# A change to a kernel

A Trainium2 kernel in raw Bass. Each change is traced through the code before it is run; then its result is given, and at the end why.

## The inputs

From the reference program:

~~~python
D_MODEL = 1024
BATCH = 1
SEQ = 256
DEPTH = 2
A_HEADS = 4
A_DK = 128
A_DV = 256
A_QK = A_HEADS * A_DK
A_V = A_HEADS * A_DV
GATE_SOFT_CAP = 15.0
B_HEADS = 8
B_DK = 128
B_DV = 128
B_WIDTH = B_HEADS * B_DK
CONV_K = 4
CHUNK = 64
D_FF = ((8 * D_MODEL // 3 + 255) // 256) * 256
DEEPNORM_ALPHA = (2.0 * DEPTH) ** 0.25
DEEPNORM_BETA = (8.0 * DEPTH) ** -0.25
LN_EPS = 1e-5
RMS_EPS = 1e-6
IN_SIZES = (A_QK, A_QK, A_V, A_V, A_HEADS, A_HEADS, 3 * B_WIDTH, B_WIDTH, B_HEADS, B_HEADS, D_MODEL, D_MODEL)
N_IN = sum(IN_SIZES)
SPLIT_POINTS = tuple(int(v) for v in np.cumsum(IN_SIZES)[:-1])
HEAD_DIM = 64
D_RNN = D_MODEL // 2
H_RNN = D_RNN // HEAD_DIM
RNN_BLOCK = D_RNN // H_RNN
CONV_W = 4
RG_C = 8.0
H_FOX = (D_MODEL // 2) // HEAD_DIM
FOX_W = H_FOX * HEAD_DIM
H_SB = D_MODEL // HEAD_DIM
SB_W = H_SB * HEAD_DIM
D_FF_2 = 11 * D_MODEL // 4
Q_BLOCK = 128
N_EVEN = (DEPTH + 1) // 2
N_ODD = DEPTH // 2
HY_IN = 2 * D_RNN + 3 * FOX_W + H_FOX
HY_MIX = D_RNN + FOX_W
def setup_inputs(seed=0):
    out = dict(first_inputs(seed))
    for name, value in second_inputs(seed + 1).items():
        if name != "x":
            out[name + "_2"] = value
    return out
def setup_inputs(seed=0):
    import zlib
    import numpy as np
    out = dict(_drawn_inputs(seed))
    spreads = {}
    factors = {'b_igate': 8.0,
     'g_mlstm_norm': 49.804,
     'g_gdn_norm': 8.0,
     'rg_conv_b_2': 3.22,
     'rg_gate_b_2': 23.084,
     'fox_qk_norm_2': 4.15}
    for name, (base, spread) in spreads.items():
        noise = np.random.default_rng([zlib.crc32(name.encode()), seed]).standard_normal(out[name].shape)
        drawn = base * np.exp(spread * noise) if base else spread * noise
        out[name] = jnp.asarray(drawn.astype(out[name].dtype))
    for name, factor in factors.items():
        out[name] = (out[name] * factor).astype(out[name].dtype)
    return out
~~~

## The kernel

This version passes the check below. Parts that the changes do not touch are left out, as marked.

~~~python
import math
from contextlib import ExitStack
import numpy as np
import concourse.bass as bass
from concourse import mybir
F32 = mybir.dt.float32
F32R = mybir.dt.float32r
ALU = mybir.AluOpType
ACT = mybir.ActivationFunctionType
AX = mybir.AxisListType
P = 128
DEPTH = 2
D = 1024
S = 256
TT = S // P
KT = D // P
D_FF = 2816
FPAIRS = D_FF // (2 * P)
UNIT = 2048
RING = 3
# ... lines 21 to 31 left out
BRANCH_UNITS = 8
ZB_UNITS = 4
OUT_UNITS = 4
MIX1_UNITS = QKV_UNITS + QKA_UNITS + VA_UNITS + OA_UNITS + BRANCH_UNITS + ZB_UNITS + BRANCH_UNITS + OUT_UNITS
FFN_UNITS = 3 * FPAIRS
# ... lines 37 to 42 left out
class Chain:
    def __init__(self, engine, sem):
        self.engine, self.sem, self.n = engine, sem, 0
    def step(self, ins):
        ins.then_inc(self.sem, 1)
        self.n += 1
    def settle(self):
        self.engine.wait_ge(self.sem, self.n)
class Weights:
    def __init__(self, nc, enter, raw, hi, lo):
        self.nc, self.raw, self.hi, self.lo = nc, raw, hi, lo
        self.loaded = [enter(nc.semaphore(f"unit_loaded_{i}")) for i in range(RING)]
        self.hi_done = enter(nc.semaphore("unit_hi_done"))
        self.lo_done = enter(nc.semaphore("unit_lo_done"))
        self.used = enter(nc.semaphore("unit_used"))
        self.hi_next = self.lo_next = 0
    def sems(self):
        return [*self.loaded, self.hi_done, self.lo_done, self.used]
    def load(self, sp, src, u, turn=0):
        slot = u % RING
        if u >= RING:
            sp.wait_ge(self.lo_done, u - RING + 1 + RING * turn)
        sp.dma_start(self.raw[:, slot, :], src).then_inc(self.loaded[slot], 16)
    def split_hi(self, act, u, turn=0):
        slot = u % RING
        act.wait_ge(self.loaded[slot], 16 * (u // RING + 1) + 16 * turn)
        if u >= RING:
            act.wait_ge(self.used, u - RING + 1 + RING * turn)
        act.activation(self.hi[:, slot, :], self.raw[:, slot, :], ACT.Copy).then_inc(self.hi_done, 1)
    def split_lo(self, dve, u, turn=0):
        slot = u % RING
        dve.wait_ge(self.hi_done, u + 1 + RING * turn)
        dve.tensor_tensor(self.lo[:, slot, :], self.raw[:, slot, :], self.hi[:, slot, :].bitcast(F32),
                          ALU.subtract).then_inc(self.lo_done, 1)
    def hi_through(self, act, u):
        while self.hi_next <= u:
            self.split_hi(act, self.hi_next)
            self.hi_next += 1
    def lo_through(self, dve, u):
        while self.lo_next <= u:
            self.split_lo(dve, self.lo_next)
            self.lo_next += 1
    def pair(self, u, shape, *index):
        def view(t):
# ... lines 87 to 93 stand in the diff
            if not first:
# ... lines 95 to 113 stand in the diff
        pe.matmul(acc[:, b, :], zero[:, :], xT[0][:, 0:2, :].rearrange("p a b -> p (a b)"), start=True, stop=False, skip_group_check=True)
# ... lines 115 to 129 stand in the diff
                act.wait_ge(w.used, u + 3 + RING * turn if pair else u + 2)
            act.activation(hT_hi[:, f, :], h[:, f, :], ACT.Copy).then_inc(sem["hT_hi_done"], 1)
    w.hi_through(act, u0 + 2)
    hidden(u0, 0, 0)
    with act.Fori(0, FPAIRS - 2) as i:
        for j in range(3):
            w.split_hi(act, u0 + 3 + j, i)
# ... lines 137 to 150 stand in the diff
    w.lo_through(dve, u0 + 2)
    hidden(0, 0)
    with dve.Fori(0, FPAIRS - 2) as i:
        for j in range(3):
            w.split_lo(dve, u0 + 3 + j, i)
# ... lines 156 to 166 stand in the diff
        w.load(sp, up_w(i + 2, 0), u0 + 5, i)
    last = u0 + 3 * (FPAIRS - 1)
# ... lines 169 to 181 stand in the diff
        for half in range(2):
            cols = slice(half * 512, (half + 1) * 512)
            chain.step(dve.scalar_tensor_tensor(x[:, t, cols], x[:, t, cols], ALPHA, acc[:, 2 * t + half, :],
                                                ALU.mult, ALU.add))
    chain.settle()
    for t in range(TT):
        for half in range(2):
# ... lines 189 to 192 left out
    dve.wait_ge(sem["std_done"], 1)
# ... lines 194 to 203 left out
    for t in range(TT):
        dve.tensor_tensor(x[:, t, :], x[:, t, :], shift, ALU.add).then_inc(sem["x_normed"], 1)
def layer_norm_scalar(act, stats, eps, sem):
    mean_var, std, _, _ = stats
    act.wait_ge(sem["var_done"], TT)
    act.activation(std, mean_var[:, :, 1], ACT.Sqrt, bias=eps).then_inc(sem["std_done"], 1)
def transposed_scalar(act, ps, xT_hi, sem):
    for j in range(4):
        act.wait_ge(sem["xT_mm"], j + 1)
        act.activation(xT_hi[:, 2 * j:2 * j + 2, :].rearrange("p a b -> p (a b)"), ps[:, 4 + j, :], ACT.Copy)\
           .then_inc(sem["xT_hi_done"], 1)
def transposed_vector(dve, ps, xT, sem):
    for j in range(4):
        dve.wait_ge(sem["xT_hi_done"], j + 1)
        part = slice(2 * j, 2 * j + 2)
        dve.tensor_tensor(xT[1][:, part, :].rearrange("p a b -> p (a b)"), ps[:, 4 + j, :],
                          xT[0][:, part, :].rearrange("p a b -> p (a b)").bitcast(F32),
                          ALU.subtract).then_inc(sem["xT_ready"], 1)
NORM_SEMS = ["var_done", "std_done", "norm_rows", "x_normed", "xT_mm", "xT_hi_done", "xT_ready"]
FFN_SEMS = ["h_done", "hT_ready", "gate_done", "hT_hi_done", "acc_done"]
# ... lines 224 to 233 left out
def block_one(nc, a):
    with ExitStack() as ctx:
        enter = ctx.enter_context
        def sb(name, shape, dt=F32):
            return enter(nc.sbuf_tensor(name, shape, dt))
        ps = enter(nc.psum_tensor("ps", [P, 8, 512], F32))
# ... lines 240 to 242 left out
        xT = [sb(n, [P, KT, S], F32R) for n in ("xT_hi", "xT_lo")]
        abT = [sb(n, [P, KT, S], F32R) for n in ("abT_hi", "abT_lo")]
        hT = [sb(n, [P, 2, S], F32R) for n in ("hT_hi", "hT_lo")]
        wg = [sb(n, [P, KT, N_GATES], F32R) for n in ("wg_hi", "wg_lo")]
        zero = sb("zero", [P, P], F32R)
# ... lines 248 to 257 left out
        ident, tri, strict, ones = (cm[:, i * P:(i + 1) * P] for i in range(4))
# ... lines 259 to 276 left out
        g24, t8, li, z, zabs, sp = small(2, 24), small(2, 8), small(2, 4), small(2, 12), small(2, 12), small(2, 12)
# ... lines 278 to 290 left out
        junk = scratch[:, 1536:1792]
# ... lines 292 to 295 left out
        gate = scratch[:, 4608:5120].rearrange("p (f t) -> p f t", f=2)
# ... lines 297 to 299 left out
        acc = ps[:, 0:4, :]
        up_ps = ps[:, 4:6, :]
# ... lines 302 to 307 left out
        sem = {n: enter(nc.semaphore(n)) for n in MIX1_SEMS}
        norm1 = {n: enter(nc.semaphore(f"{n}_1")) for n in NORM_SEMS}
        norm2 = {n: enter(nc.semaphore(f"{n}_2")) for n in NORM_SEMS + FFN_SEMS}
        steps = {n: enter(nc.semaphore(f"{n}_steps")) for n in ("scalar", "vector")}
# ... lines 312 to 316 left out
        U_BB = U_ZB + ZB_UNITS
        U_OUT = U_BB + BRANCH_UNITS
        U_FFN = U_OUT + OUT_UNITS
        assert U_FFN == MIX1_UNITS and U_FFN % RING == 0
        intro = {n: enter(nc.semaphore(f"intro_{n}")) for n in ["loaded", "x_normed", "xT_mm", "xT_hi_done", "xT_ready"]}
# ... lines 322 to 336 stand in the diff
            @block.vector
            def _(dve):
                transposed_vector(dve, ps, xT, intro)
        end_stage(nc, intro.values())
        with nc.Fori(0, DEPTH) as layer:
            with nc.Block() as block:
                @block.sync
                def _(sp_):
# ... lines 345 to 358 left out
                    for name, dst in (("ln1_g", ln_gain), ("ln1_b", ln_shift)):
                        sp_.dma_start(dst, a[name][bass.ds(layer, 1)].rearrange("l n -> (l n)").partition_broadcast(P))\
                           .then_inc(norm1["norm_rows"], 16)
                    def up_w(pair, f):
                        return a["up"][bass.ds(layer, 1), bass.ds(pair, 1) if not isinstance(pair, int) else slice(pair, pair + 1), f]\
                            .rearrange("l a p n -> (l a p) n")
                    def down_w(pair):
# ... lines 366 to 373 left out
                def _(act):
# ... lines 375 to 386 left out
                            act.activation(sq[:, u % 2].rearrange("p a b -> p (a b)"), tiles, ACT.Square).then_inc(sem["sq_done"], 1)
# ... lines 388 to 441 left out
                    for hd in range(A_HEADS):
                        for t in range(TT):
# ... lines 444 to 446 left out
                            act.activation(junk, va[:, t, hd, 0:A_DV], ACT.Square,
                                           accum_out=rs4[:, t, hd:hd + 1]).then_inc(sem["ha_sq"], 1)
                    act.wait_ge(sem["ha_sq"], 8)
                    act.activation(rs4, rs4, ACT.Sqrt, bias=eps_rms, scale=1.0 / A_DV).then_inc(sem["ha_std"], 1)
                    def gate_tiles(u0, func, before):
                        for i in range(4):
# ... lines 453 to 459 left out
                            if n == 4:
                                act.wait_ge(w.used, U_ZB)
                            act.activation(abT[0][:, 2 * i:2 * i + 2, :].rearrange("p a b -> p (a b)"), abF[:, n % 2, :],
                                           ACT.Copy).then_inc(sem["ab_hi"], 1)
                    def branch_gates(u0, before):
                        for i in range(KT):
                            w.hi_through(act, u0 + i + 2)
                            act.wait_ge(w.used, u0 + i + 1)
# ... lines 468 to 475 left out
                    for j in range(4):
                        act.wait_ge(sem["yp_done"], KT + 2 * j + 2)
                        act.wait_ge(w.used, U_OUT)
                        act.activation(abT[0][:, 2 * j:2 * j + 2, :], yF[:, 2 * j:2 * j + 2, :], ACT.Copy)\
                           .then_inc(sem["yT_hi"], 1)
# ... lines 481 to 487 stand in the diff
                def _(pool):
# ... lines 489 to 492 left out
                    pool.memset(zero[:, :].bitcast(F32), 0.0).then_inc(sem["masks"], 1)
# ... lines 494 to 497 left out
                def _(dve):
# ... lines 499 to 711 left out
                    def gated_tiles(u0, before):
                        for i in range(4):
# ... lines 714 to 722 left out
                            part = [v[:, 2 * i:2 * i + 2, :].rearrange("p a b -> p (a b)") for v in abT]
                            dve.tensor_tensor(part[1], abF[:, n % 2, :], part[0].bitcast(F32), ALU.subtract)\
                               .then_inc(sem["ab_done"], 1)
                    def branch(u0, before):
                        for i in range(KT):
# ... lines 728 to 733 left out
                            else:
                                chain.step(dve.tensor_tensor(sg[:, n % 2, :], sg[:, n % 2, :], ps[:, i % 4, S:2 * S], ALU.mult))
                                chain.settle()
                                dve.tensor_tensor(yF[:, i, :], yF[:, i, :], sg[:, n % 2, :], ALU.add).then_inc(sem["yp_done"], 1)
# ... lines 738 to 741 left out
                    for j in range(4):
                        dve.wait_ge(sem["yT_hi"], j + 1)
                        part = slice(2 * j, 2 * j + 2)
                        dve.tensor_tensor(abT[1][:, part, :], yF[:, part, :], abT[0][:, part, :].bitcast(F32), ALU.subtract)\
                           .then_inc(sem["yT_done"], 1)
                    w.lo_through(dve, U_FFN)
# ... lines 748 to 755 stand in the diff
                def _(pe):
                    def tiles(u, bank, rhs):
# ... lines 758 to 762 left out
                        mm.then_inc(w.used, 1)
                    def group(u, banks, lhs):
                        for half in range(2):
                            pe.wait_ge(w.lo_done, u + half + 1)
# ... lines 767 to 772 left out
                            mm.then_inc(w.used, 1)
# ... lines 774 to 780 left out
                        pe.wait_ge(sem["sq_done"], u + 1)
# ... lines 782 to 904 left out
                    for i in range(KT):
# ... lines 906 to 910 left out
                        tiles(U_BB + i, i % 4, (xT, abT))
                    pe.wait_ge(sem["yp_done"], 2 * KT)
# ... lines 913 to 924 stand in the diff
D_RNN = 512
# ... lines 926 to 959 stand in the diff
                                     ALU.mult, ALU.add).then_inc(sem["x_added"], 1)
class Parts:
    pass
def split_tiles(pe, w, ps, u, bank, rhs):
    pe.wait_ge(w.lo_done, u + 1)
    for j in range(2):
        for k in range(KT):
            mm = split_matmul(pe, ps[:, bank, j * S:(j + 1) * S], w.pair(u, (16, P), j * KT + k, slice(None)),
                              (rhs[0][:, k, :], rhs[1][:, k, :]), k == 0, k == KT - 1)
    mm.then_inc(w.used, 1)
def split_group(pe, w, ps, u, banks, lhs):
    for half in range(2):
        pe.wait_ge(w.lo_done, u + half + 1)
# ... lines 973 to 978 left out
        mm.then_inc(w.used, 1)
def end_stage(nc, sems):
    numbers = sorted(s.num for s in sems)
    first = numbers[0]
    for n, after in zip(numbers, [*numbers[1:], None]):
        if after != n + 1:
# ... lines 985 to 1023 stand in the diff
    pe.matmul(p.ps[rows, bank, 0:S], v[:, 0, cols], weights[:, 0:S], start=True, stop=False, skip_group_check=True)
    return pe.matmul(p.ps[rows, bank, P:S], v[:, 1, cols], weights[:, S:384], start=False, stop=True,
                     skip_group_check=True)
HYBRID_SEMS = RMS_SEMS + [
    "params", "wf_hi", "wf_ready", "pads", "u_copied", "gelu_done", "xc_done", "gate_mm", "ri_done", "lam_abs", "lam_ln",
# ... lines 1029 to 1040 stand in the diff
        wf_raw = sb("wf_raw", [P, KT * FOX_HEADS])
# ... lines 1042 to 1058 left out
        ps, ident, tri, ones = p.ps, p.ident, p.tri, p.ones
# ... lines 1060 to 1064 left out
        mx, sums = sm[:, 136:152].rearrange("p (h t) -> p h t", t=TT), sm[:, 152:168].rearrange("p (h t) -> p h t", t=TT)
# ... lines 1066 to 1079 stand in the diff
                for g in range(2):
                    for b in range(8):
                        r = (b % 2) * HD
                        sp.dma_start(gw[r:r + HD, g, b // 2, r:r + HD], a["rg_gate_w_2"][0, g, b]).then_inc(sem["params"], 16)
# ... lines 1084 to 1091 stand in the diff
                pool.memset(gw[:, :, :, :], 0.0).then_inc(sem["pads"], 1)
                pool.memset(uc[:, :, 0:3], 0.0).then_inc(sem["pads"], 1)
                pool.memset(one, 1.0).then_inc(sem["pads"], 1)
# ... lines 1095 to 1114 stand in the diff
                    w.hi_through(act, U_QKV + 2 * i + 2)
                    act.wait_ge(w.used, U_QKV + 2 * i + 2)
# ... lines 1117 to 1125 left out
                act.activation(lam1, lam1, ACT.Ln, bias=one).then_inc(sem["lam_ln"], 1)
                act.activation(f2, f2, ACT.Ln, bias=one).then_inc(sem["lam_ln"], 1)
                for g in range(2):
                    for j in range(4):
                        act.wait_ge(sem["gate_mm"], 2 * g + j // 2 + 1)
                        act.activation(ri[:, g, j, :], ps[:, 2 * g + j // 2, (j % 2) * S:(j % 2 + 1) * S], ACT.Sigmoid,
                                       bias=gate_b[:, g, j:j + 1]).then_inc(sem["ri_done"], 1)
# ... lines 1133 to 1137 left out
                act.activation(th[:, :, :], th[:, :, :], ACT.Sqrt).then_inc(sem["root_done"], 1)
                act.wait_ge(sem["qk_ss"], 2)
                act.activation(qs, qs, ACT.Sqrt, bias=p.eps, scale=1.0 / HD).then_inc(sem["qk_std"], 1)
# ... lines 1141 to 1147 left out
                for hd in range(FOX_HEADS):
                    act.wait_ge(sem["max_done"], 2 * hd + 2)
                    for t in range(TT):
                        cols = slice(0, P) if t == 0 else slice(P, 384)
                        act.activation(zs[:, hd % 2, cols], zs[:, hd % 2, cols], ACT.Exp, bias=mx[:, hd, t:t + 1],
                                       accum_out=sums[:, hd, t:t + 1]).then_inc(sem["p_exp"], 1)
# ... lines 1154 to 1156 left out
                    act.activation(pT[:, hd % 2, :], ps[:, 4 + hd % 2, 0:384], ACT.Copy).then_inc(sem["pT_done"], 1)
# ... lines 1158 to 1174 stand in the diff
                        tap, src, dst = conv_w[:, c, j:j + 1], uc[:, c, j:j + S], xc[:, c, :]
                        if j == 0:
                            ins = dve.tensor_scalar(dst, src, tap, conv_b[:, c:c + 1], ALU.mult, ALU.add)
                        else:
                            ins = dve.scalar_tensor_tensor(dst, src, tap, dst, ALU.mult, ALU.add)
# ... lines 1180 to 1244 left out
                for t in range(TT):
                    for i in range(2):
                        part = qkv[:, t, i, :].rearrange("p (h d) -> p h d", d=HD)
# ... lines 1248 to 1253 left out
                for hd in range(FOX_HEADS):
# ... lines 1255 to 1269 left out
                    for t in range(TT):
                        part = z[:, 0:P] if t == 0 else z[:, P:384]
                        dve.tensor_scalar(part, part, sums[:, hd, t:t + 1], None, ALU.mult).then_inc(sem["p_done"], 1)
# ... lines 1273 to 1275 left out
                for j in range(4):
# ... lines 1277 to 1289 stand in the diff
                    for k in range(KT):
                        mm = split_matmul(pe, f_ps[:, t, :], (p.xT[0][:, k, t * P:(t + 1) * P], p.xT[1][:, k, t * P:(t + 1) * P]),
# ... lines 1292 to 1298 stand in the diff
                    elif i == 1:
# ... lines 1300 to 1302 left out
                    split_group(pe, w, ps, U_QKV + 2 * i, ((2 * i) % 4, (2 * i + 1) % 4), p.xT)
# ... lines 1304 to 1354 left out
                    heads_out(pe, p, hd, 6 + (hd // 2) % 2, qkv[:, :, 2, :], pT[:, hd % 2, :]).then_inc(sem["o_mm"], 1)
# ... lines 1356 to 1370 stand in the diff
        v = sb("sb_v", [P, TT, D])
        ln = sb("sb_ln", [P, 2, 384])
# ... lines 1373 to 1379 stand in the diff
        with nc.Block() as block:
# ... lines 1381 to 1396 stand in the diff
                    w.hi_through(act, U_V + 2 * i + 2)
                    act.wait_ge(w.used, U_V + 2 * i + 2)
# ... lines 1399 to 1404 stand in the diff
                        act.wait_ge(sem["sp_done"], hd - 1)
# ... lines 1406 to 1410 left out
                    act.activation(l, l, ACT.Ln, bias=p.one).then_inc(sem["ln_done"], 1)
# ... lines 1412 to 1418 left out
                for hd in range(SB_HEADS):
                    if hd + 1 < SB_HEADS:
                        softplus(hd + 1)
                    exponentials(hd)
# ... lines 1423 to 1434 stand in the diff
                    dve.wait_ge(sem["ln_done"], hd + 1)
# ... lines 1436 to 1454 left out
                for hd in range(SB_HEADS):
                    if hd + 1 < SB_HEADS:
                        softplus(hd + 1)
                    weights(hd)
# ... lines 1459 to 1476 stand in the diff
                def scores(hd):
                    rows = slice(HD * (hd % 2), HD * (hd % 2) + HD)
# ... lines 1479 to 1503 left out
                    heads_out(pe, p, hd, 4 + (hd // 2) % 2, v, wt[:, hd % 2, :]).then_inc(sem["o_mm"], 1)
# ... lines 1505 to 1511 stand in the diff
        def sb(name, shape, dt=F32):
            return enter(nc.sbuf_tensor(name, shape, dt))
        p = Parts()
        p.x = a["x_sb"]
        p.ps = enter(nc.psum_tensor("ps2", [P, 8, 512], F32))
        p.ring = (sb("raw2", [P, RING, UNIT]), sb("w2_hi", [P, RING, UNIT], F32R), sb("w2_lo", [P, RING, UNIT], F32R))
        p.xT = [sb(n, [P, KT, S], F32R) for n in ("x2T_hi", "x2T_lo")]
        p.hT = [sb(n, [P, 2, S], F32R) for n in ("h2T_hi", "h2T_lo")]
        p.zero = sb("zero2", [P, P], F32R)
        p.xn = sb("xn", [P, TT, D])
        p.junk = sb("junk2", [P, D])[:, :]
        p.gate, p.h = sb("gate2", [P, 2, S]), sb("h2", [P, 2, S])
        cm = sb("cm2", [P, a["masks2"].shape[1]])
        p.gain = sb("gain2", [P, KT])
        sm = sb("sm2", [P, 8])
        p.ss, p.std, p.eps, p.one = sm[:, 0:2], sm[:, 2:4], sm[:, 4:5], sm[:, 5:6]
        p.ident, p.tri, p.strict, p.ones, p.neg_from, p.neg_ones = (cm[:, i * P:(i + 1) * P] for i in range(6))
        p.causal = cm[:, 6 * P:8 * P]
        p.acc, p.up_ps = p.ps[:, 0:4, :], p.ps[:, 4:6, :]
        with ExitStack() as c2:
            loaded = c2.enter_context(nc.semaphore("constants2"))
            with nc.Block() as block:
# ... lines 1534 to 1538 left out
                def _(pool):
                    pool.memset(p.zero[:, :].bitcast(F32), 0.0)
# ... lines 1541 to 1552 stand in the diff
        a["x_sb"] = x
        block_one(nc, a)
        block_two(nc, a)
        with ExitStack() as c:
            stored = c.enter_context(nc.semaphore("stored"))
# ... lines 1558 to 1574 left out
def _masks():
# ... lines 1576 to 1583 left out
    ident, ones = np.eye(P), np.ones((P, P))
# ... lines 1585 to 1610 left out
    ffn = [_units_of_ffn(i["w_ffn_up"][l], i["w_ffn_down"][l]) for l in range(DEPTH)]
    ffn += [_units_of_ffn(i["ffn_w_in_2"][l, j], i["ffn_w_out_2"][l, j]) for l in range(DEPTH) for j in range(2)]
    hy = i["hy_w_in_2"][0]
    w2h = np.concatenate([_units_by_tiles(hy[:, 0:1024]), _units_by_groups(hy[:, 1024:2560]), _units_by_groups(i["hy_w_out_2"][0])])
    sbw = i["sb_w_qkv_2"][0]
    w2s = np.concatenate([_units_by_tiles(sbw[:, 0:2048]), _units_by_groups(sbw[:, 2048:]), _units_by_groups(i["sb_w_out_2"][0])])
# ... lines 1617 to 1644 left out
~~~

## The check

Each version is built for the chip and then run in the instruction-level simulator with its race detector on. The run must end, and the outputs must be finite and agree with the reference within bounds. A version can fail by a data race, a semaphore race, a deadlock, NaN or inf, wrong values, a read of memory that it has not written, or a refusal by the build. The simulator fills memory that was never written with NaN and refuses most reads of bytes that still belong to an earlier tile.

## Change 1, to the kernel above

~~~diff
--- before.py
+++ after.py
@@ -87,7 +87,7 @@
             v = t[:, u % RING, :].rearrange("p (a b) -> p a b", b=shape[1])
             return v[(slice(None), *index)]
         return view(self.hi), view(self.lo)
-def ffn_tensor(pe, w, u0, xT, hT, acc, up_ps, zero, sem):
+def ffn_tensor(pe, w, u0, xT, hT, acc, up_ps, zero, sem, xT_ready, xT_by_tile):
     def up(u, turn, first=False):
         for f in range(2):
             pe.wait_ge(w.lo_done, u + f + 1 + RING * turn)
@@ -95,19 +95,23 @@
                 pe.wait_ge(sem["h_done"], f + 1 + 2 * turn)
             for part in range(2):
                 for k in range(KT):
+                    if first and f == part == 0:
+                        pe.wait_ge(xT_ready, (k + 1) if xT_by_tile else k // 2 + 1)
                     mm = split_matmul(pe, up_ps[:, f, part * S:(part + 1) * S],
                                       w.pair(u + f, (16, P), part * KT + k, slice(None)),
                                       (xT[0][:, k, :], xT[1][:, k, :]), k == 0, k == KT - 1)
             mm.then_inc(w.used, 1)
-    def down(u, turn, pairs_before):
+    def down(u, turn, pairs_before, last=False):
         pe.wait_ge(w.lo_done, u + 1 + RING * turn)
         pe.wait_ge(sem["hT_ready"], pairs_before + 1 + turn)
-        for f in range(2):
-            for t in range(TT):
+        for t in range(TT):
+            for f in range(2):
                 for half in range(2):
                     mm = split_matmul(pe, acc[:, 2 * t + half, :],
                                       (hT[0][:, f, t * P:(t + 1) * P], hT[1][:, f, t * P:(t + 1) * P]),
-                                      w.pair(u, (4, 512), 2 * f + half, slice(None)), False, False)
+                                      w.pair(u, (4, 512), 2 * f + half, slice(None)), False, last and f == 1)
+            if last and t < TT - 1:
+                mm.then_inc(sem["acc_done"], 1)
         mm.then_inc(w.used, 1)
     up(u0, 0, first=True)
     for b in range(4):
@@ -115,15 +119,14 @@
     with pe.Fori(0, FPAIRS - 1) as i:
         up(u0 + 2, i)
         down(u0 + 4, i, 0)
-    down(u0 + 2 + 3 * (FPAIRS - 1), 0, FPAIRS - 1)
-    for b in range(4):
-        mm = pe.matmul(acc[:, b, :], zero[:, :], xT[0][:, 0:2, :].rearrange("p a b -> p (a b)"), start=False, stop=True, skip_group_check=True)
-    mm.then_inc(sem["acc_done"], 1)
-def ffn_scalar(act, w, u0, up_ps, gate, h, hT_hi, sem):
-    def hidden(u, pair, turn):
+    down(u0 + 2 + 3 * (FPAIRS - 1), 0, FPAIRS - 1, last=True)
+def ffn_scalar(act, w, u0, up_ps, gate, h, hT_hi, sem, ahead):
+    def hidden(u, pair, turn, ahead=0):
         for f in range(2):
             act.wait_ge(w.used, u + f + 1 + RING * turn)
             act.activation(gate[:, f, :], up_ps[:, f, 0:S], ACT.Silu).then_inc(sem["gate_done"], 1)
+        if ahead:
+            w.hi_through(act, u0 + FFN_UNITS)
         for f in range(2):
             act.wait_ge(sem["h_done"], 2 * pair + f + 1 + 2 * turn)
             if f == 0:
@@ -137,14 +140,18 @@
         hidden(u0 + 2, 1, i)
     w.hi_next = u0 + 3 * (FPAIRS - 1)
     w.hi_through(act, u0 + 3 * FPAIRS - 1)
-    hidden(u0 + 2 + 3 * (FPAIRS - 2), FPAIRS - 1, 0)
-def ffn_vector(dve, w, u0, up_ps, gate, h, hT, sem):
-    def hidden(pair, turn):
+    hidden(u0 + 2 + 3 * (FPAIRS - 2), FPAIRS - 1, 0, ahead)
+    if ahead:
+        w.hi_through(act, u0 + FFN_UNITS + 1)
+def ffn_vector(dve, w, u0, up_ps, gate, h, hT, sem, ahead):
+    def hidden(pair, turn, ahead=0):
         if pair:
             dve.wait_ge(sem["hT_ready"], pair + turn)
         for f in range(2):
             dve.wait_ge(sem["gate_done"], 2 * pair + f + 1 + 2 * turn)
             dve.tensor_tensor(h[:, f, :], gate[:, f, :], up_ps[:, f, S:2 * S], ALU.mult).then_inc(sem["h_done"], 1)
+        if ahead:
+            w.lo_through(dve, u0 + FFN_UNITS)
         dve.wait_ge(sem["hT_hi_done"], 2 * pair + 2 + 2 * turn)
         dve.tensor_tensor(hT[1][:, :, :], h[:, :, :], hT[0][:, :, :].bitcast(F32), ALU.subtract)\
            .then_inc(sem["hT_ready"], 1)
@@ -156,11 +163,16 @@
         hidden(1, i)
     w.lo_next = u0 + 3 * (FPAIRS - 1)
     w.lo_through(dve, u0 + 3 * FPAIRS - 1)
-    hidden(FPAIRS - 1, 0)
-def ffn_load(sp, w, u0, up_w, down_w):
+    hidden(FPAIRS - 1, 0, ahead)
+    if ahead:
+        w.lo_through(dve, u0 + FFN_UNITS + 1)
+def ffn_load_first(sp, w, u0, up_w):
     for f in range(2):
         w.load(sp, up_w(0, f), u0 + f)
     w.load(sp, up_w(1, 0), u0 + 2)
+def ffn_load(sp, w, u0, up_w, down_w, first=0):
+    if not first:
+        ffn_load_first(sp, w, u0, up_w)
     with sp.Fori(0, FPAIRS - 2) as i:
         w.load(sp, up_w(i + 1, 1), u0 + 3, i)
         w.load(sp, down_w(i), u0 + 4, i)
@@ -169,13 +181,15 @@
     w.load(sp, up_w(FPAIRS - 1, 1), last)
     w.load(sp, down_w(FPAIRS - 2), last + 1)
     w.load(sp, down_w(FPAIRS - 1), last + 2)
-def norm_transposes(pe, ps, x, ident, sem):
-    for j in range(4):
-        for k in range(2):
-            for t in range(TT):
+def norm_transposes(pe, ps, x, ident, ready, sem):
+    for t in range(TT):
+        pe.wait_ge(ready[0], ready[1] * (t + 1))
+        for j in range(4):
+            for k in range(2):
                 mm = pe.transpose(ps[:, 4 + j, k * S + t * P:k * S + (t + 1) * P],
                                   x[:, t, (2 * j + k) * P:(2 * j + k + 1) * P], ident[:, :])
-        mm.then_inc(sem["xT_mm"], 1)
+            if t == TT - 1:
+                mm.then_inc(sem["xT_mm"], 1)
 def layer_norm_vector(dve, chain, x, acc, gain, shift, stats, sem):
     mean_var, std, rstd, raw_stats = stats
     for t in range(TT):
@@ -322,15 +336,15 @@
         with nc.Block() as block:
             @block.sync
             def _(sp):
-                sp.dma_start(x[:, :, :], a["x"][0].rearrange("(t p) n -> p t n", p=P)).then_inc(intro["x_normed"], 16)
+                for t in range(TT):
+                    sp.dma_start(x[:, t, :], a["x"][0, t * P:(t + 1) * P, :]).then_inc(intro["x_normed"], 16)
                 sp.dma_start(cm[:, :], a["masks"]).then_inc(intro["loaded"], 16)
                 sp.dma_start(sel[:, :, :], a["sel"]).then_inc(intro["loaded"], 16)
                 sp.wait_ge(intro["loaded"], 32)
             @block.tensor
             def _(pe):
                 pe.wait_ge(intro["loaded"], 32)
-                pe.wait_ge(intro["x_normed"], 16)
-                norm_transposes(pe, ps, x, ident, intro)
+                norm_transposes(pe, ps, x, ident, (intro["x_normed"], 16), intro)
             @block.scalar
             def _(act):
                 transposed_scalar(act, ps, xT[0], intro)
@@ -481,7 +495,7 @@
                     w.hi_through(act, U_FFN + 0)
                     layer_norm_scalar(act, stats, eps_ln, norm1)
                     transposed_scalar(act, ps, xT[0], norm1)
-                    ffn_scalar(act, w, U_FFN, up_ps, gate, h, hT[0], norm2)
+                    ffn_scalar(act, w, U_FFN, up_ps, gate, h, hT[0], norm2, 0)
                     layer_norm_scalar(act, stats, eps_ln, norm2)
                     transposed_scalar(act, ps, xT[0], norm2)
                 @block.gpsimd
@@ -748,8 +762,8 @@
                     dve.wait_ge(w.used, U_FFN)
                     layer_norm_vector(dve, chain, x, acc, ln_gain, ln_shift, stats, norm1)
                     transposed_vector(dve, ps, xT, norm1)
-                    ffn_vector(dve, w, U_FFN, up_ps, gate, h, hT, norm2)
-                    dve.wait_ge(norm2["acc_done"], 1)
+                    ffn_vector(dve, w, U_FFN, up_ps, gate, h, hT, norm2, 0)
+                    dve.wait_ge(w.used, U_FFN + FFN_UNITS)
                     layer_norm_vector(dve, chain, x, acc, ln_gain, ln_shift, stats, norm2)
                     transposed_vector(dve, ps, xT, norm2)
                 @block.tensor
@@ -913,12 +927,9 @@
                     pe.wait_ge(sem["yT_done"], 4)
                     for half in range(2):
                         group(U_OUT + 2 * half, (half, 2 + half), abT)
-                    pe.wait_ge(norm1["x_normed"], TT)
-                    norm_transposes(pe, ps, x, ident, norm1)
-                    pe.wait_ge(norm1["xT_ready"], 4)
-                    ffn_tensor(pe, w, U_FFN, xT, hT, acc, up_ps, zero, norm2)
-                    pe.wait_ge(norm2["x_normed"], TT)
-                    norm_transposes(pe, ps, x, ident, norm2)
+                    norm_transposes(pe, ps, x, ident, (norm1["x_normed"], 1), norm1)
+                    ffn_tensor(pe, w, U_FFN, xT, hT, acc, up_ps, zero, norm2, norm1["xT_ready"], False)
+                    norm_transposes(pe, ps, x, ident, (norm2["x_normed"], 1), norm2)
             end_stage(nc, [*w.sems(), *sem.values(), *norm1.values(), *norm2.values(), *steps.values()])
 HD = 64
 FOX_HEADS, SB_HEADS = 8, 16
@@ -926,34 +937,39 @@
 RG_C = 8.0
 RNN_UNITS, FOX_QKV_UNITS, HY_OUT_UNITS = 4, 6, 4
 SB_QK_UNITS, SB_V_UNITS, SB_OUT_UNITS = 8, 4, 4
-RMS_SEMS = ["sq_done", "std_done", "x_normed", "xT_mm", "xT_hi_done", "xT_ready", "gain_cols", "acc_done"]
-def rms_scalar(act, chain, x, junk, ss, std, eps, ps, gain, xT_hi, sem):
-    for t in range(TT):
-        if t:
-            chain.settle()
-        if t < TT - 1:
-            chain.step(act.activation(junk, x[:, t, :], ACT.Square, accum_out=ss[:, t:t + 1]))
-        else:
-            act.activation(junk, x[:, t, :], ACT.Square, accum_out=ss[:, t:t + 1]).then_inc(sem["sq_done"], 1)
+RMS_SEMS = ["sq_done", "sq1_done", "std_done", "x_normed", "xT_mm", "xT_hi_done", "xT_ready", "gain_cols", "acc_done"]
+def rms_scalar(act, x, junk, ss, std, eps, ps, gain, xT_hi, sem):
+    act.preload_act_table_set("sqrt_and_others")
+    act.activation(junk, x[:, 0, :], ACT.Square, accum_out=ss[:, 0:1]).then_inc(sem["sq_done"], 1)
     act.wait_ge(sem["sq_done"], 1)
-    act.activation(std, ss, ACT.Sqrt, bias=eps, scale=1.0 / D).then_inc(sem["std_done"], 1)
+    act.activation(std[:, 0:1], ss[:, 0:1], ACT.Sqrt, bias=eps, scale=1.0 / D).then_inc(sem["std_done"], 1)
+    act.wait_ge(sem["sq1_done"], 1)
+    act.activation(std[:, 1:2], ss[:, 1:2], ACT.Sqrt, bias=eps, scale=1.0 / D).then_inc(sem["std_done"], 1)
     act.wait_ge(sem["gain_cols"], 16)
     for k in range(KT):
         act.wait_ge(sem["xT_mm"], k // 2 + 1)
         act.activation(xT_hi[:, k, :], ps[:, 4 + k // 2, (k % 2) * S:(k % 2 + 1) * S], ACT.Copy,
                        scale=gain[:, k:k + 1]).then_inc(sem["xT_hi_done"], 1)
-def rms_vector(dve, chain, x, xn, std, ps, gain, xT, sem):
-    dve.wait_ge(sem["std_done"], 1)
-    chain.step(dve.reciprocal(std, std))
-    chain.settle()
+def rms_vector(dve, chain, x, xn, ss, std, ps, gain, xT, sem):
+    dve.tensor_tensor_reduce(xn[:, 1, :], x[:, 1, :], x[:, 1, :], 1.0, 0.0, ALU.mult, ALU.add, ss[:, 1:2])\
+       .then_inc(sem["sq1_done"], 1)
     for t in range(TT):
+        dve.wait_ge(sem["std_done"], t + 1)
+        chain.step(dve.reciprocal(std[:, t:t + 1], std[:, t:t + 1]))
+        chain.settle()
+        if t:
+            dve.wait_ge(sem["sq1_done"], 1)
         dve.tensor_scalar(xn[:, t, :], x[:, t, :], std[:, t:t + 1], None, ALU.mult).then_inc(sem["x_normed"], 1)
     for k in range(KT):
         dve.wait_ge(sem["xT_hi_done"], 2 * (k // 2) + 2)
         dve.scalar_tensor_tensor(xT[1][:, k, :], ps[:, 4 + k // 2, (k % 2) * S:(k % 2 + 1) * S], gain[:, k:k + 1],
                                  xT[0][:, k, :].bitcast(F32), ALU.mult, ALU.subtract).then_inc(sem["xT_ready"], 1)
-def add_to_x(dve, x, acc, factor, sem):
+def add_to_x(dve, w, units, x, acc, factor, sem, by_tile=False):
     for t in range(TT):
+        if by_tile and t == 0:
+            dve.wait_ge(sem["acc_done"], 1)
+        else:
+            dve.wait_ge(w.used, units)
         for half in range(2):
             cols = slice(half * 512, (half + 1) * 512)
             dve.scalar_tensor_tensor(x[:, t, cols], acc[:, 2 * t + half, :], factor, x[:, t, cols],
@@ -985,39 +1001,38 @@
             nc.sync.sem_clear(range(first, n + 1))
             first = after
     nc.all_engine_barrier()
-def ffn_stage(nc, p, a, n, name):
+def ffn_stage(nc, p, a, n, name, u0, last=False):
     with ExitStack() as ctx:
-        w = Weights(nc, ctx.enter_context, *p.ring)
+        w = p.w
+        ahead = 0 if last else 1
         sem = {s: ctx.enter_context(nc.semaphore(f"{name}_{s}")) for s in
                dict.fromkeys(RMS_SEMS + FFN_SEMS + ["x_added", "scalar_steps", "vector_steps"])}
         with nc.Block() as block:
             @block.sync
             def _(sp):
                 sp.dma_start(p.gain[:, :], a["ffn_norm_2"][n]).then_inc(sem["gain_cols"], 16)
-                ffn_load(sp, w, 0,
+                ffn_load(sp, w, u0,
                          lambda pair, f: a["up"][DEPTH + n, bass.ds(pair, 1) if not isinstance(pair, int) else slice(pair, pair + 1), f]
                          .rearrange("a p n -> (a p) n"),
                          lambda pair: a["dn"][DEPTH + n, bass.ds(pair, 1) if not isinstance(pair, int) else slice(pair, pair + 1)]
-                         .rearrange("a p n -> (a p) n"))
+                         .rearrange("a p n -> (a p) n"), first=3 if u0 else 0)
+                if not last:
+                    p.load_first(sp, u0 + FFN_UNITS)
             @block.scalar
             def _(act):
-                w.hi_through(act, 0)
-                rms_scalar(act, Chain(act, sem["scalar_steps"]), p.x, p.junk, p.ss, p.std, p.eps, p.ps, p.gain, p.xT[0], sem)
-                ffn_scalar(act, w, 0, p.up_ps, p.gate, p.h, p.hT[0], sem)
+                rms_scalar(act, p.x, p.junk, p.ss, p.std, p.eps, p.ps, p.gain, p.xT[0], sem)
+                act.preload_act_table_set("silu_and_others")
+                ffn_scalar(act, w, u0, p.up_ps, p.gate, p.h, p.hT[0], sem, ahead)
             @block.vector
             def _(dve):
-                w.lo_through(dve, 0)
-                rms_vector(dve, Chain(dve, sem["vector_steps"]), p.x, p.xn, p.std, p.ps, p.gain, p.xT, sem)
-                ffn_vector(dve, w, 0, p.up_ps, p.gate, p.h, p.hT, sem)
-                dve.wait_ge(sem["acc_done"], 1)
-                add_to_x(dve, p.x, p.acc, 0.5, sem)
+                rms_vector(dve, Chain(dve, sem["vector_steps"]), p.x, p.xn, p.ss, p.std, p.ps, p.gain, p.xT, sem)
+                ffn_vector(dve, w, u0, p.up_ps, p.gate, p.h, p.hT, sem, ahead)
+                add_to_x(dve, w, u0 + FFN_UNITS, p.x, p.acc, 0.5, sem, by_tile=True)
             @block.tensor
             def _(pe):
-                pe.wait_ge(sem["x_normed"], TT)
-                norm_transposes(pe, p.ps, p.xn, p.ident, sem)
-                pe.wait_ge(sem["xT_ready"], KT)
-                ffn_tensor(pe, w, 0, p.xT, p.hT, p.acc, p.up_ps, p.zero, sem)
-        end_stage(nc, [*w.sems(), *sem.values()])
+                norm_transposes(pe, p.ps, p.xn, p.ident, (sem["x_normed"], 1), sem)
+                ffn_tensor(pe, w, u0, p.xT, p.hT, p.acc, p.up_ps, p.zero, sem, sem["xT_ready"], True)
+        end_stage(nc, sem.values())
 def heads_out(pe, p, hd, bank, v, weights, first_wait=None):
     rows = slice(HD * (hd % 2), HD * (hd % 2) + HD)
     cols = slice(HD * hd, HD * (hd + 1))
@@ -1029,12 +1044,12 @@
     "lam_done", "log_a", "a_done", "th_done", "one_minus", "root_done", "b_done", "y_rnn", "y_hi", "y_lo", "qkv_done",
     "f_mm", "f_ready", "f_ln", "logf", "cum_mm", "cums", "qk_ss", "qk_std", "qk_normed", "qkT_mm", "qkT_done", "s_mm", "z_done",
     "max_done", "p_exp", "p_done", "pT_mm", "pT_done", "o_mm", "o_done", "x_added", "scalar_steps", "vector_steps"]
-def hybrid_stage(nc, p, a):
+def hybrid_stage(nc, p, a, u0):
     with ExitStack() as ctx:
         enter = ctx.enter_context
         def sb(name, shape, dt=F32):
             return enter(nc.sbuf_tensor(name, shape, dt))
-        w = Weights(nc, enter, *p.ring)
+        w = p.w
         sem = {s: enter(nc.semaphore(f"hybrid_{s}")) for s in HYBRID_SEMS}
         yT = [sb(n, [P, KT, S], F32R) for n in ("hy_yT_hi", "hy_yT_lo")]
         wf = [sb(n, [P, KT, FOX_HEADS], F32R) for n in ("wf_hi", "wf_lo")]
@@ -1066,14 +1081,12 @@
         one = sm[:, 168:169]
         f_ps = ps[:, 7, 0:16].rearrange("p (t h) -> p t h", t=TT)
         cum_ps = ps[:, 7, 32:64].rearrange("p (a t h) -> p a t h", a=2, t=TT)
-        U_QKV = RNN_UNITS
+        U_QKV = u0 + RNN_UNITS
         U_OUT = U_QKV + FOX_QKV_UNITS
         with nc.Block() as block:
             @block.sync
             def _(sp):
                 sp.dma_start(p.gain[:, :], a["mix_norm_2"][0]).then_inc(sem["gain_cols"], 16)
-                for u in range(RING):
-                    w.load(sp, a["w2h"][u], u)
                 sp.dma_start(wf_raw[:, :], a["wf"]).then_inc(sem["params"], 16)
                 sp.dma_start(pp[:, :], a["pp"]).then_inc(sem["params"], 16)
                 sp.wait_ge(sem["pads"], 1)
@@ -1084,8 +1097,9 @@
                 sp.dma_start(fb[:, :], a["fox_fgate_b_2"][0].partition_broadcast(P)).then_inc(sem["params"], 16)
                 for i in range(2):
                     sp.dma_start(qk_gain[:, i, :], a["fox_qk_norm_2"][0, i].partition_broadcast(P)).then_inc(sem["params"], 16)
-                for u in range(RING, U_OUT + HY_OUT_UNITS):
-                    w.load(sp, a["w2h"][u], u)
+                for u in range(u0 + RING, U_OUT + HY_OUT_UNITS):
+                    w.load(sp, a["w2h"][u - u0], u)
+                p.load_first(sp, U_OUT + HY_OUT_UNITS)
             n_params = 16 * (2 + 16 + 3)
             @block.gpsimd
             def _(pool):
@@ -1095,20 +1109,19 @@
             @block.scalar
             def _(act):
                 chain = Chain(act, sem["scalar_steps"])
-                w.hi_through(act, 1)
-                rms_scalar(act, chain, p.x, p.junk, p.ss, p.std, p.eps, ps, p.gain, p.xT[0], sem)
+                rms_scalar(act, p.x, p.junk, p.ss, p.std, p.eps, ps, p.gain, p.xT[0], sem)
                 act.wait_ge(sem["params"], n_params)
                 act.activation(wf[0][:, :, :].rearrange("p a b -> p (a b)"), wf_raw[:, :], ACT.Copy).then_inc(sem["wf_hi"], 1)
-                w.hi_through(act, 2)
+                w.hi_through(act, u0 + 2)
                 act.wait_ge(sem["pads"], 3)
                 for i in range(2):
-                    w.hi_through(act, i + 2)
-                    act.wait_ge(w.used, i + 1)
+                    w.hi_through(act, u0 + i + 2)
+                    act.wait_ge(w.used, u0 + i + 1)
                     act.activation(uc[:, 2 * i:2 * i + 2, 3:], ps[:, i, :].rearrange("p (a b) -> p a b", a=2), ACT.Copy)\
                        .then_inc(sem["u_copied"], 1)
                 for i in range(2):
-                    w.hi_through(act, i + 4)
-                    act.wait_ge(w.used, i + 3)
+                    w.hi_through(act, u0 + i + 4)
+                    act.wait_ge(w.used, u0 + i + 3)
                     act.activation(gl[:, 2 * i:2 * i + 2, :].rearrange("p a b -> p (a b)"), ps[:, 2 + i, :],
                                    ACT.Gelu_apprx_tanh).then_inc(sem["gelu_done"], 1)
                 for i in range(3):
@@ -1158,17 +1171,16 @@
                 for j in range(4):
                     act.wait_ge(sem["o_done"], j + 1)
                     act.activation(yT[0][:, 4 + j, :], yF[:, j, :], ACT.Copy).then_inc(sem["y_hi"], 1)
-                w.hi_through(act, U_OUT + 3)
+                w.hi_through(act, U_OUT + 5)
             @block.vector
             def _(dve):
                 chain = Chain(dve, sem["vector_steps"])
-                w.lo_through(dve, 1)
-                rms_vector(dve, chain, p.x, p.xn, p.std, ps, p.gain, p.xT, sem)
+                rms_vector(dve, chain, p.x, p.xn, p.ss, p.std, ps, p.gain, p.xT, sem)
                 dve.wait_ge(sem["wf_hi"], 1)
                 dve.tensor_tensor(wf[1][:, :, :].rearrange("p a b -> p (a b)"), wf_raw[:, :],
                                   wf[0][:, :, :].rearrange("p a b -> p (a b)").bitcast(F32), ALU.subtract)\
                    .then_inc(sem["wf_ready"], 1)
-                w.lo_through(dve, 3)
+                w.lo_through(dve, u0 + 3)
                 dve.wait_ge(sem["u_copied"], 2)
                 for j in range(4):
                     for c in range(4):
@@ -1277,13 +1289,11 @@
                     dve.wait_ge(sem["y_hi"], 2 + j + 1)
                     dve.tensor_tensor(yT[1][:, 4 + j, :], yF[:, j, :], yT[0][:, 4 + j, :].bitcast(F32), ALU.subtract)\
                        .then_inc(sem["y_lo"], 1)
-                w.lo_through(dve, U_OUT + 3)
-                dve.wait_ge(w.used, U_OUT + HY_OUT_UNITS)
-                add_to_x(dve, p.x, p.acc, 1.0, sem)
+                w.lo_through(dve, U_OUT + 5)
+                add_to_x(dve, w, U_OUT + HY_OUT_UNITS, p.x, p.acc, 1.0, sem)
             @block.tensor
             def _(pe):
-                pe.wait_ge(sem["x_normed"], TT)
-                norm_transposes(pe, ps, p.xn, ident, sem)
+                norm_transposes(pe, ps, p.xn, ident, (sem["x_normed"], 1), sem)
                 pe.wait_ge(sem["xT_ready"], KT)
                 pe.wait_ge(sem["wf_ready"], 1)
                 for t in range(TT):
@@ -1292,7 +1302,7 @@
                                           (wf[0][:, k, :], wf[1][:, k, :]), k == 0, k == KT - 1)
                 mm.then_inc(sem["f_mm"], 1)
                 for u in range(RNN_UNITS):
-                    split_tiles(pe, w, ps, u, u, p.xT)
+                    split_tiles(pe, w, ps, u0 + u, u, p.xT)
                 for i in range(3):
                     if i == 0:
                         pe.wait_ge(sem["u_copied"], 2)
@@ -1356,15 +1366,15 @@
                 pe.wait_ge(sem["y_lo"], 6)
                 for half in range(2):
                     split_group(pe, w, ps, U_OUT + 2 * half, (half, 2 + half), yT)
-        end_stage(nc, [*w.sems(), *sem.values()])
+        end_stage(nc, sem.values())
 SB_SEMS = RMS_SEMS + ["qk_done", "v_done", "z_mm", "abs_done", "ln_done", "sp_done", "e_mm", "e_min", "w_exp", "w_done", "o_mm",
                       "y_hi", "y_lo", "x_added", "scalar_steps", "vector_steps"]
-def stick_stage(nc, p, a):
+def stick_stage(nc, p, a, u0):
     with ExitStack() as ctx:
         enter = ctx.enter_context
         def sb(name, shape, dt=F32):
             return enter(nc.sbuf_tensor(name, shape, dt))
-        w = Weights(nc, enter, *p.ring)
+        w = p.w
         sem = {s: enter(nc.semaphore(f"stick_{s}")) for s in SB_SEMS}
         yT = [sb(n, [P, KT, S], F32R) for n in ("sb_yT_hi", "sb_yT_lo")]
         qkT = sb("sb_qkT", [P, 16, S])
@@ -1373,7 +1383,7 @@
         sp_ = sb("sb_sp", [P, 2, 384])
         wt = sb("sb_w", [P, 2, 384])
         ps = p.ps
-        U_V = SB_QK_UNITS
+        U_V = u0 + SB_QK_UNITS
         U_OUT = U_V + SB_V_UNITS
         def diagonals(t):
             return t.rearrange("p (a b) -> p a b", b=P)[:, 0:3:2, :]
@@ -1381,16 +1391,16 @@
             @block.sync
             def _(sp):
                 sp.dma_start(p.gain[:, :], a["mix_norm_2"][1]).then_inc(sem["gain_cols"], 16)
-                for u in range(U_OUT + SB_OUT_UNITS):
-                    w.load(sp, a["w2s"][u], u)
+                for u in range(u0 + RING, U_OUT + SB_OUT_UNITS):
+                    w.load(sp, a["w2s"][u - u0], u)
+                p.load_first(sp, U_OUT + SB_OUT_UNITS)
             @block.scalar
             def _(act):
                 chain = Chain(act, sem["scalar_steps"])
-                w.hi_through(act, 1)
-                rms_scalar(act, chain, p.x, p.junk, p.ss, p.std, p.eps, ps, p.gain, p.xT[0], sem)
+                rms_scalar(act, p.x, p.junk, p.ss, p.std, p.eps, ps, p.gain, p.xT[0], sem)
                 for u in range(SB_QK_UNITS):
-                    w.hi_through(act, u + 2)
-                    act.wait_ge(w.used, u + 1)
+                    w.hi_through(act, u0 + u + 2)
+                    act.wait_ge(w.used, u0 + u + 1)
                     act.activation(qkT[:, 2 * u:2 * u + 2, :].rearrange("p a b -> p (a b)"), ps[:, u % 4, :], ACT.Copy,
                                    scale=HD ** -0.5 if u < 4 else 1.0).then_inc(sem["qk_done"], 1)
                 for i in range(2):
@@ -1399,6 +1409,7 @@
                     for t in range(TT):
                         act.activation(v[:, t, i * 512:(i + 1) * 512], ps[:, 2 * i + t, :], ACT.Copy).then_inc(sem["v_done"], 1)
                 w.hi_through(act, U_OUT + 2)
+                act.preload_act_table_set("natural_log_exp_and_others")
                 def softplus(hd):
                     act.wait_ge(sem["z_mm"], hd + 1)
                     if hd >= 2:
@@ -1423,12 +1434,11 @@
                     if hd >= 2 and hd % 2 == 0:
                         output(hd // 2 - 1)
                 output(SB_HEADS // 2 - 1)
-                w.hi_through(act, U_OUT + 3)
+                w.hi_through(act, U_OUT + 5)
             @block.vector
             def _(dve):
                 chain = Chain(dve, sem["vector_steps"])
-                w.lo_through(dve, 1)
-                rms_vector(dve, chain, p.x, p.xn, p.std, ps, p.gain, p.xT, sem)
+                rms_vector(dve, chain, p.x, p.xn, p.ss, p.std, ps, p.gain, p.xT, sem)
                 w.lo_through(dve, U_OUT + 2)
                 strict2 = p.strict.unsqueeze(1).broadcast_to([P, 2, P])
                 def softplus(hd):
@@ -1459,18 +1469,16 @@
                     if hd >= 2 and hd % 2 == 0:
                         output(hd // 2 - 1)
                 output(SB_HEADS // 2 - 1)
-                w.lo_through(dve, U_OUT + 3)
-                dve.wait_ge(w.used, U_OUT + SB_OUT_UNITS)
-                add_to_x(dve, p.x, p.acc, 1.0, sem)
+                w.lo_through(dve, U_OUT + 5)
+                add_to_x(dve, w, U_OUT + SB_OUT_UNITS, p.x, p.acc, 1.0, sem)
             @block.tensor
             def _(pe):
-                pe.wait_ge(sem["x_normed"], TT)
-                norm_transposes(pe, ps, p.xn, p.ident, sem)
+                norm_transposes(pe, ps, p.xn, p.ident, (sem["x_normed"], 1), sem)
                 pe.wait_ge(sem["xT_ready"], KT)
                 for u in range(SB_QK_UNITS):
                     if u >= 4:
                         pe.wait_ge(sem["qk_done"], u - 3)
-                    split_tiles(pe, w, ps, u, u % 4, p.xT)
+                    split_tiles(pe, w, ps, u0 + u, u % 4, p.xT)
                 for i in range(2):
                     pe.wait_ge(sem["qk_done"], 6 + 2 * i)
                     split_group(pe, w, ps, U_V + 2 * i, (2 * i, 2 * i + 1), p.xT)
@@ -1505,7 +1513,7 @@
                 pe.wait_ge(sem["y_lo"], 8)
                 for half in range(2):
                     split_group(pe, w, ps, U_OUT + 2 * half, (half, 2 + half), yT)
-        end_stage(nc, [*w.sems(), *sem.values()])
+        end_stage(nc, sem.values())
 def block_two(nc, a):
     with ExitStack() as ctx:
         enter = ctx.enter_context
@@ -1541,12 +1549,26 @@
                     pool.memset(p.eps, RMS_EPS)
                     pool.memset(p.one, 1.0)
             end_stage(nc, [loaded])
-        ffn_stage(nc, p, a, 0, "ffn0")
-        hybrid_stage(nc, p, a)
-        ffn_stage(nc, p, a, 1, "ffn1")
-        ffn_stage(nc, p, a, 2, "ffn2")
-        stick_stage(nc, p, a)
-        ffn_stage(nc, p, a, 3, "ffn3")
+        p.w = Weights(nc, enter, *p.ring)
+        stages = [("ffn", 0), ("hybrid", 0), ("ffn", 1), ("ffn", 2), ("stick", 0), ("ffn", 3)]
+        units = {"ffn": FFN_UNITS, "hybrid": RNN_UNITS + FOX_QKV_UNITS + HY_OUT_UNITS,
+                 "stick": SB_QK_UNITS + SB_V_UNITS + SB_OUT_UNITS}
+        u0 = 0
+        for (kind, n), after in zip(stages, [*stages[1:], None]):
+            def load_first(sp, u, after=after):
+                if after[0] == "ffn":
+                    ffn_load_first(sp, p.w, u, lambda pair, f: a["up"][DEPTH + after[1], pair, f])
+                else:
+                    for j in range(RING):
+                        p.w.load(sp, a["w2h" if after[0] == "hybrid" else "w2s"][j], u + j)
+            p.load_first = load_first
+            if kind == "ffn":
+                ffn_stage(nc, p, a, n, f"ffn{n}", u0, last=after is None)
+            elif kind == "hybrid":
+                hybrid_stage(nc, p, a, u0)
+            else:
+                stick_stage(nc, p, a, u0)
+            u0 += units[kind]
 def program(nc, a, out):
     with ExitStack() as ctx:
         x = ctx.enter_context(nc.sbuf_tensor("x", [P, TT, D], F32))
~~~

### Trace

1. The hunks, in order.
- `ffn_tensor`: per-k waits on `xT_ready` inside the first `up`; `down` runs t outside f; the last `down` stops the acc groups and raises `acc_done` after t=0; the closing zero matmuls go.
- `ffn_scalar`, `ffn_vector`: units of the next stage are split ahead. `ffn_load_first` is separated from `ffn_load`.
- `norm_transposes`: t outermost, with a wait per t; `xT_mm` rises on t=1.
- Intro: the load of x becomes two DMAs on `intro["x_normed"]`, and PE waits 16, then 32.
- Block one: new arguments; the vector engine waits on `w.used` in place of `acc_done`.
- RMS: ss and std are handled per tile, with `sq1_done` and `tensor_tensor_reduce`. `add_to_x` works by tile.
- Stages: one `Weights` object `p.w` with running u0; its semaphores are no longer cleared; `load_first` and table preloads are added.

2. `down` order. The acc banks are opened by `pe.matmul(acc[:, b, :], zero[:, :], ..., start=True, stop=False`. In each `down`, t=0 now does f=0 and f=1 on banks 0 and 1, then t=1 does banks 2 and 3. The sums have the same terms. `last and f == 1` ends each bank. `acc_done` rises on t=0, half=1, f=1. By the Trainium skill's TensorE page, matmuls complete in program order, so banks 0 and 1 are finished at that point while PE writes only banks 2 and 3. `add_to_x` reads banks 0 and 1 at t=0 and waits `w.used` for t=1. This holds.

3. Ring across stages. FPAIRS is 11 and FFN_UNITS is 33, so u0 runs 0, 33, 47, 80, 113, 129. Slots follow u % 3 with no restart. `split_hi` of U = u0+33 waits used >= u0+31. `hidden` for the last pair has already waited for u0+30 and u0+31, so that is met. Loading U needs lo_done >= u0+31, which is given by `w.lo_through(dve, u0 + 3 * FPAIRS - 1)`.
Could ACT wait there for ever? DVE reaches its lo of U after both `h_done` increments, and these wait for `gate_done`, which ACT raised before the split, and for DVE's own earlier `hT_ready`. U+1 needs used >= u0+32, from the `down` of the pair before, whose hT was made earlier. No cycle appears.

4. Mixer stages. Hybrid starts with hi and lo done through u0+1. hi of u0+2 needs used >= u0, already met. hi of u0+3 needs used u0+1, and PE reaches that with unit u0. The tail `U_OUT + 5` needs used U_OUT+3 for its last unit, which PE gives at the third output unit. The stick stage counts alike. No deadlock shows in the printed lines.

5. Intro load. The lines are:
`for t in range(TT): sp.dma_start(x[:, t, :], ...).then_inc(intro["x_normed"], 16)`
and, on PE, `pe.wait_ge(ready[0], ready[1] * (t + 1))` with (x_normed, 16). For t=0 the wait is >= 16; for t=1 it is >= 32.
Does >= 16 mean that tile 0 landed? Both DMAs are issued from SP with nothing between them, so both are in flight. Each has 128 partitions and so runs on 16 engines, each posting +1. Eleven from tile 0 and five from tile 1 also give 16. The Trainium skill's DMA page warns of exactly this: two DMAs in flight sharing one semaphore let the lower wait pass before the first has fully landed, and completion is not FIFO per issuing engine.
Does another wait close it? `pe.wait_ge(intro["loaded"], 32)` counts the cm and sel DMAs, which were issued later; as completion is not ordered between DMAs, it says nothing about x. Before the change there was one DMA and one wait for its full 16. So a wait can now be met by increments of different DMAs, and the t=0 transposes may read x[:, 0, :] while it is being written. This is a fault. The other grouped DMA counts visible, `loaded` at 32 and `params` at `n_params`, wait for the full sum.

6. RMS. `tensor_tensor_reduce` writes xn[:, 1, :] as scratch and ss[:, 1:2]; the later write of xn[:, 1, :] comes after `dve.wait_ge(sem["sq1_done"], 1)`. ACT reads ss[:, 1:2] after the same semaphore. std columns 0 and 1 are separate, and each reciprocal follows `std_done` t+1 and settles. PE waits `x_normed` per t, raised by DVE in order. These values are ordered.

7. Transposes and xT in block one. `xT_mm` rises at t=1 for each j, when both halves of bank 4+j are complete, and the next writes go to other banks. The first `up` writes bank 4 after xT_ready >= 1, and there one increment covers the whole of bank 4. This closes.

8. The same in `ffn_stage`, with `xT_by_tile` True. k=0 waits `xT_ready` >= 1 and writes up_ps[:, 0, 0:256], in bank 4. DVE's k=1 step reads `ps[:, 4 + k // 2, (k % 2) * S:...]`, which is bank 4, columns 256:512, on the same partitions.
Does lo_done hold PE back? In ffn0, yes: lo of unit 0 comes after `rms_vector` in the DVE queue. In ffn1, u0=47, hybrid's `w.lo_through(dve, U_OUT + 5)` already split units 47 and 48, so `pe.wait_ge(w.lo_done, u + f + 1 ...)` is met at once. PE may then write bank 4 while DVE reads it. The PSUM page calls two engines on one bank and quadrant at one time a collision even at disjoint columns. That is a second fault, met after block one.

9. Semaphores of `p.w` are not cleared before block_two's ExitStack frees them, and `stored` is taken afterwards. Whether it gets one of these numbers, or a clear, is not printed; no weight is placed on it.

10. Two faults remain. The intro wait comes first in the program: >= 16 on a semaphore fed by two DMAs in flight. The bank 4 conflict comes later, from ffn1 on. The forecast is a semaphore race at the intro load, with a PSUM conflict as the next candidate should the checker treat DMAs of one queue as ordered.

Verdict before the run: it fails with a semaphore race (chance of passing: 10 in 100).

### Result

The version failed with a data race.

~~~text
PsumBankConflict: PSUM bank conflict (core 0): PE WRITE(ps2) and the earlier DVE READ(ps2) both use PSUM bank 4, partitions 0-31, and nothing orders them: the earlier instruction is DVE instruction #1351 and engine PE is only synchronized with DVE instructions through #1350.
Prior Instruction I-7218 : DVE TensorScalarPtr wait:S[ffn1_xT_hi_done]>=2 out=[dt.float32r@x2T_lo_set+256:[[2048, 128], [1, 256]]] in=[dt.float32@ps2_set+2304:[[4096, 128], [1, 256]], dt.float32@gain2_set+1:[[8, 128], [1, 1]], dt.float32@x2T_hi_set+256:[[2048, 128], [1, 256]]] op0=AluOpType.mult reverse0=False op1=AluOpType.subtract reverse1=False apply_transpose=False is_tensor_scalar_addr=False is_scalar_tensor_tensor=True is_tensor_tensor_scan=False negate_second_output=False  update:S[ffn1_xT_ready]++1
Current Instruction I-7320 :  PE Matmult wait:S[ffn1_xT_ready]>=1 out=[dt.float32@ps2_set+2048:[[4096, 128], [1, 256]]] in=[dt.float32r@x2T_hi_set:[[2048, 128], [1, 256]], dt.float32r@w2_hi_set+4096:[[6144, 128], [1, 128]]] start_tensor_calc=True stop_tensor_calc=False tile_size=(128, 128) tile_position=(0, 0) 
~~~

## Trying a fix

Step 8 found this. I-7320 is PE's k=0 matmul, released by ffn1_xT_ready >= 1; I-7218 is DVE's k=1 read, DVE #1351, with PE synchronized only through #1350. The repair must wait for both increments of a bank; block one's count already does.

~~~diff
--- before.py
+++ after.py
@@ -97,5 +97,5 @@
                 for k in range(KT):
                     if first and f == part == 0:
-                        pe.wait_ge(xT_ready, (k + 1) if xT_by_tile else k // 2 + 1)
+                        pe.wait_ge(xT_ready, 2 * (k // 2) + 2 if xT_by_tile else k // 2 + 1)
                     mm = split_matmul(pe, up_ps[:, f, part * S:(part + 1) * S],
                                       w.pair(u + f, (16, P), part * KT + k, slice(None)),
~~~

The waits become 2, 2, 4, 4, 6, 6, 8, 8, within the eight increments, so both bank 4 reads precede PE's first write, and bank 5 is written only after count 8. DVE's steps need nothing from these matmuls, so no cycle arises. Later stages are newly reached: the uncleared p.w semaphores before stored could still fail. The intro's shared count remains a hazard on silicon, though the run went past it. Chance of passing: 77 in 100.

The patched version passed the check.

The pass confirms that bank 4 is ordered in every stage run; the patched version was not run on a chip. The cause's "both increments of a bank" is needed for bank 4 alone: at k=2, 4 and 6 PE still writes bank 4, where 3, 5 and 7 would do, so that overlap is given up. The `stored` doubt did not show. The try's remark that the intro's shared count "remains a hazard on silicon" is wrong: PE's wait for `loaded` >= 32 covers both x loads, as shown below.

## Why change 1 failed

The rule comes from the message and from the Trainium skill's PSUM page: TensorE and VectorE must not touch one bank and quadrant at once, disjoint columns included. Before the change, `pe.wait_ge(sem["xT_ready"], KT)` put all of DVE's reads ahead of the first `up`.

If the two accesses overlap, a chip raises `PSUM_COLLISION`, and the page measured wrong data in colliding reads. This kernel was not run on a chip.

The trace in hindsight. Steps 5 and 10 went wrong. Step 8 had the failing bank, stage and lines correctly, but step 10 put the intro wait first: "The forecast is a semaphore race at the intro load".

That ranking rested on step 5, which said that the wait for `loaded` >= 32 "says nothing about x". SP issues both x loads before the load of cm, and PE waits for `loaded` before any wait on `x_normed`. The cm load covers 128 partitions, as the x loads do, so each runs on all 16 engines, and a count of 32 needs the cm increment of every engine. By the DMA page each such increment is a strongly ordered write, which lands only after every earlier write from its engine. When PE gets past 32, both x tiles and their increments have therefore landed.

Step 5's arithmetic, 11 and 5 increments making 16, would matter only if PE waited on `x_normed` alone. Both runs got past the intro with no report there.

What could have moved the ranking is on the page. In ffn1 no wait orders PE's k=0 write against DVE's k=1 read, whereas the wait for `loaded` stands in front of the intro's transposes. Steps 2, 3 and 4 recount correctly.

To carry over. When one wait for all pieces is split into waits per piece, count how many pieces share a PSUM bank, and let the first write to that bank wait for every other engine's read of it. Check also whether work moved ahead, here the early lo splits, has removed a wait that hid the gap in another stage.
